# A change to a kernel

A Trainium2 kernel in Tile. Each change is traced through the code before it is run; then its result is given, and at the end why.

## The inputs

From the reference program:

~~~python
D_MODEL = 1024
BATCH = 1
SEQ = 512
DEPTH = 1
D_RNN = 1344
RNN_BLOCKS = 16
RNN_BLOCK_W = D_RNN // RNN_BLOCKS
RNN_CONV_W = 4
LRU_C = 8.0
N_HEADS = 16
N_KV = 4
HEAD_DIM = 64
GROUP = N_HEADS // N_KV
CMP_LEN = 32
CMP_STRIDE = 16
CMP_HIDDEN = 128
SEL_LEN = 64
N_SELECT = 16
WINDOW = 512
Q_BLOCK = 64
D_FF = 3 * D_MODEL
FFN_CONV_W = 3
EPS = 1e-6
NEG = -1e30
FORCE = 1e6
kernel_name = 'hybrid_rglru_nsa_convffn'
_drawn_inputs = setup_inputs
def setup_inputs(seed: int = 0) -> dict:
    key = jax.random.key(seed)
    k = jax.random.split(key, 28)
    def nrm(kk, shape, scale):
        return jax.random.normal(kk, shape, jnp.float32) * scale
    d, hd = D_MODEL, HEAD_DIM
    n_in = 2 * D_RNN + N_HEADS * hd + 6 * N_KV * hd + 3 * N_HEADS + 2 * d
    u = jax.random.uniform(k[9], (D_RNN,), jnp.float32, 0.9, 0.999)
    sg = u ** (1.0 / LRU_C)
    lam = jnp.log(sg) - jnp.log1p(-sg)
    return {
        'x': nrm(k[0], (BATCH, SEQ, d), 1.0),
        'norm1_g': 1.0 + nrm(k[1], (d,), 0.02),
        'w_in': nrm(k[2], (d, n_in), d ** -0.5),
        'rnn_conv_w': nrm(k[3], (RNN_CONV_W, D_RNN), RNN_CONV_W ** -0.5),
        'rnn_conv_b': nrm(k[4], (D_RNN,), 0.02),
        'rg_w_a': nrm(k[5], (RNN_BLOCKS, RNN_BLOCK_W, RNN_BLOCK_W), RNN_BLOCK_W ** -0.5),
        'rg_b_a': nrm(k[6], (D_RNN,), 0.02),
        'rg_w_x': nrm(k[7], (RNN_BLOCKS, RNN_BLOCK_W, RNN_BLOCK_W), RNN_BLOCK_W ** -0.5),
        'rg_b_x': nrm(k[8], (D_RNN,), 0.02),
        'lru_lambda': lam,
        'w_rnn_out': nrm(k[10], (D_RNN, d), D_RNN ** -0.5),
        'q_norm_g': 1.0 + nrm(k[11], (hd,), 0.02),
        'k_cmp_norm_g': 1.0 + nrm(k[12], (hd,), 0.02),
        'k_slc_norm_g': 1.0 + nrm(k[13], (hd,), 0.02),
        'k_win_norm_g': 1.0 + nrm(k[14], (hd,), 0.02),
        'cmp_pe_k': nrm(k[15], (CMP_LEN, hd), 0.1),
        'cmp_w1_k': nrm(k[16], (CMP_LEN * hd, CMP_HIDDEN), (CMP_LEN * hd) ** -0.5),
        'cmp_w2_k': nrm(k[17], (CMP_HIDDEN, hd), CMP_HIDDEN ** -0.5),
        'cmp_pe_v': nrm(k[18], (CMP_LEN, hd), 0.1),
        'cmp_w1_v': nrm(k[19], (CMP_LEN * hd, CMP_HIDDEN), (CMP_LEN * hd) ** -0.5),
        'cmp_w2_v': nrm(k[20], (CMP_HIDDEN, hd), CMP_HIDDEN ** -0.5),
        'w_attn_out': nrm(k[21], (N_HEADS * hd, d), (N_HEADS * hd) ** -0.5),
        'w_out': nrm(k[22], (d, d), d ** -0.5),
        'norm2_g': 1.0 + nrm(k[23], (d,), 0.02),
        'w_up': nrm(k[24], (d, 2 * D_FF), d ** -0.5),
        'ffn_conv_w': nrm(k[25], (FFN_CONV_W, 2 * D_FF), FFN_CONV_W ** -0.5),
        'ffn_conv_b': nrm(k[26], (2 * D_FF,), 0.02),
        'w_down': nrm(k[27], (D_FF, d), D_FF ** -0.5),
    }
def setup_inputs(seed=0):
    import zlib
    import numpy as np
    out = dict(_drawn_inputs(seed))
    spreads = {}
    factors = {'norm1_g': 6.662,
     'rg_b_a': 24.75,
     'rg_b_x': 8.0,
     'q_norm_g': 8.0,
     'k_cmp_norm_g': 50.155,
     'k_slc_norm_g': 8.0,
     'k_win_norm_g': 8.0,
     'cmp_pe_k': 8.0,
     'cmp_pe_v': 27.536,
     'norm2_g': 15.532,
     'ffn_conv_b': 15.375,
     'rnn_conv_b': 3.635}
    for name, (base, spread) in spreads.items():
        noise = np.random.default_rng([zlib.crc32(name.encode()), seed]).standard_normal(out[name].shape)
        drawn = base * np.exp(spread * noise) if base else spread * noise
        out[name] = jnp.asarray(drawn.astype(out[name].dtype))
    for name, factor in factors.items():
        out[name] = (out[name] * factor).astype(out[name].dtype)
    return out
~~~

## The kernel

This version passes the check below. Parts that the changes do not touch are left out, as marked.

~~~python
from contextlib import ExitStack
import numpy as np
import concourse.bass as bass
import concourse.tile as tile
from concourse import mybir
F32 = mybir.dt.float32
F32R = mybir.dt.float32r
I32 = mybir.dt.int32
AF = mybir.ActivationFunctionType
ALU = mybir.AluOpType
AX = mybir.AxisListType
PSUM = bass.MemoryType.PSUM
S = 512
D = 1024
D_RNN = 1344
D_FF = 3072
CH = 126
NCH = 11
NEG = -8e30
EPS = 1e-6
KO = D // 128
FC = D_FF // 128
P_G1, P_G2, P_KS, P_KW, P_KC, P_QG = 0, 8, 16, 17, 18, 19
P_CW, P_CB, P_BA, P_BX, P_LAM = 20, 64, 75, 86, 97
P_FW, P_FB = 108, 252
NP_ = 300
C_ID, C_ONE, C_MASK, C_CM, C_C01, C_BO, C_RM = 0, 128, 256, 768, 896, 1024, 1026
NC_ = 1030
def weight_plan():
    p = [("kc", 0, 1024), ("kc", 1, 1024), ("vc", 0, 1024), ("vc", 1, 1024)]
    p += [("w1k", 0, 1024), ("w1k", 1, 1024), ("ks", 0, 1024), ("kw", 0, 1024)]
    p += [("w1v", 0, 1024), ("w1v", 1, 1024), ("q", 0, 1024), ("q", 1, 1024), ("w2", 0, 192)]
    p += [("v0", 0, 912), ("v0", 1, 912), ("v0", 2, 608)]
    p += [("q", 2, 1024), ("q", 3, 1024), ("mga", 0, 1024), ("mga", 1, 1024)]
    p += [("ks", 1, 1024), ("kw", 1, 1024), ("v1", 0, 1024), ("v1", 1, 1024)]
    p += [("q", c, 1024) for c in range(4, 8)]
    p += [("mga", c, 1024) for c in range(2, 8)]
    p += [("ao", c, 1024) for c in range(8)]
    for b in range(3):
        for t in range(2 * b, min(2 * b + 2, 6)):
            for c in range(2 * t, min(2 * t + 2, NCH)):
                p.append(("rx", c, 1024))
            p.append(("rg", t, 1024 if t < 5 else 256))
        if b:
            p += [("rgate", c, 1024) for c in range(4 * b - 4, 4 * b)]
    p += [("rgate", c, 1024) for c in range(8, NCH)]
    for m in range(8):
        p += [("mgr", m, 1024), ("ro", 2 * m, 768), ("ro", 2 * m + 1, 640)]
    p += [("wo", c, 1024) for c in range(8)]
    for j in range(FC):
        p += [("up", j, 1024), ("up", FC + j, 1024)]
    p += [("dn", c, 1024) for c in range(24)]
    return p
PLAN = weight_plan()
WIDX = {(n, c): i for i, (n, c, _) in enumerate(PLAN)}
class Kern:
    def __init__(self, tc, nc, a, out, dbg=None):
        self.tc, self.nc, self.a, self.out = tc, nc, a, out
        self.dbg = dbg or {}
        self.wpos = 0
        self.wready = {}
    def _wprep(self, i):
        nc = self.nc
        name, c, n = PLAN[i]
        raw = self.wp.tile([128, 1024], F32, name="wraw", bufs=2)
        nc.sync.dma_start(raw[:, :n], self.a["w"][i, :, :n])
        hi = self.wp.tile([128, 1024], F32R, name="whi", bufs=3)
        lo = self.wp.tile([128, 1024], F32R, name="wlo", bufs=3)
        nc.scalar.copy(hi[:, :n], raw[:, :n])
        nc.vector.tensor_sub(lo[:, :n], raw[:, :n], hi[:, :n].bitcast(F32))
        self.wready[(name, c)] = (hi, lo)
    def w(self, name, c, ahead=1):
        i = WIDX[(name, c)]
        while self.wpos <= min(i + ahead, len(PLAN) - 1):
            self._wprep(self.wpos)
            self.wpos += 1
        return self.wready.pop((name, c))
    def mm3(self, ps, wt, cols, rhs, first, last):
        nc = self.nc
        wh, wl = wt
        xh, xl = rhs
        nc.tensor.matmul(ps, wh[:, cols], xh, start=first, stop=False)
        nc.tensor.matmul(ps, wh[:, cols], xl, start=False, stop=False)
        nc.tensor.matmul(ps, wl[:, cols], xh, start=False, stop=last)
    def proj(self, name, c, ps=None):
        wt = self.w(name, c)
        if ps is None:
            ps = self.ps.tile([128, S], F32, name="mm", bufs=self.mmb)
        for k in range(KO):
            self.mm3(ps, wt, slice(128 * k, 128 * k + 128), (self.xh[:, k], self.xl[:, k]), k == 0, k == KO - 1)
        return ps
    def split(self, hi, lo, src):
        self.nc.scalar.copy(hi, src)
        self.nc.vector.tensor_sub(lo, src, hi.bitcast(F32))
    def rsqrt(self, y, m, t):
        v = self.nc.vector
        v.tensor_scalar(y.bitcast(I32), m.bitcast(I32), -0.5, 1597463007.0, op0=ALU.mult, op1=ALU.add)
        for _ in range(3):
            v.tensor_mul(t, y, y)
            v.scalar_tensor_tensor(t, t, -0.5, m, ALU.mult, ALU.mult)
            v.scalar_tensor_tensor(y, t, 1.5, y, ALU.add, ALU.mult)
    def norm_in(self, k, x, gcol):
        nc = self.nc
        g = self.pp[:, gcol + k:gcol + k + 1]
        nc.scalar.activation(self.xh[:, k], x, AF.Copy, scale=g)
        nc.vector.scalar_tensor_tensor(self.xl[:, k], x, g, self.xh[:, k].bitcast(F32), ALU.mult, ALU.subtract)
    def norm_sq(self, k, x, msp, pool):
        nc = self.nc
        sq = pool.tile([128, S], F32, name="sq", bufs=2)
        sqh = pool.tile([128, S], F32R, name="sqh", bufs=2)
        sql = pool.tile([128, S], F32R, name="sql", bufs=2)
        nc.scalar.activation(sq, x, AF.Square)
        self.split(sqh, sql, sq)
        nc.tensor.matmul(msp, self.ones, sqh, start=(k == 0), stop=False)
        nc.tensor.matmul(msp, self.ones, sql, start=False, stop=(k == KO - 1))
    def norm_fin(self, msp, pool):
        nc = self.nc
        m = pool.tile([128, S], F32, name="sq", bufs=2)
        t = pool.tile([128, S], F32, name="sqt", bufs=1)
        nc.vector.tensor_scalar(m, msp, 1.0 / D, EPS, op0=ALU.mult, op1=ALU.add)
        self.rsqrt(self.rstd, m, t)
    def build(self):
        tc, nc, a = self.tc, self.nc, self.a
        tp = lambda name, **kw: tc.tile_pool(name=name, bufs=1, reuse_waits="tile", **kw)
        L = ExitStack()
        with L:
            self.cst = L.enter_context(tp("cst"))
            self.wp = L.enter_context(tp("wp"))
            xp = L.enter_context(tp("xp"))
            self.pp = self.cst.tile([128, NP_], F32, name="pp")
            self.cc = self.cst.tile([128, NC_], F32, name="cc")
            self.ones = self.cst.tile([128, 128], F32R, name="ones")
            self.rstd = self.cst.tile([128, S], F32, name="rstd")
            self.rstdt = self.cst.tile([128, 4], F32, name="rstdt")
# ... lines 135 to 138 left out
            self.xh = xp.tile([128, KO, S], F32R, name="xh")
            self.xl = xp.tile([128, KO, S], F32R, name="xl")
            R = ExitStack()
            with R:
                R2 = ExitStack()
                with R2:
                    with tp("psA", space=PSUM) as self.ps:
                        self.mmb = 2
                        with tp("at") as self.at:
                            with tp("ea1", side="right") as self.ea:
                                self.norm1()
                            with tp("ea2", side="right") as self.ea:
                                self.before_heads()
                            mgp = R.enter_context(tp("mgp", side="right"))
                            self.mga = mgp.tile([128, KO, S], F32, name="mga")
                            otp = R2.enter_context(tp("otp", side="right"))
                            self.ot = otp.tile([128, KO, S], F32, name="ot")
                            self.heads()
                    PB = ExitStack()
                    self.ps = PB.enter_context(tp("psB", space=PSUM))
                    self.mmb = 7
                    with tp("otl", side="right") as otl:
                        self.attn_out(otl)
                with tp("hgp", side="right") as hgp:
                    self.hgh = hgp.tile([128, NCH, S], F32R, name="hgh")
                    self.hgl = hgp.tile([128, NCH, S], F32R, name="hgl")
                    with tp("rnn") as self.rn:
                        self.rnn()
                    mdp = L.enter_context(tp("mdp"))
                    self.xn = mdp.tile([128, KO, S], F32, name="xn")
                    with tp("mrg") as self.mr:
                        self.mh = self.mr.tile([128, KO, S], F32R, name="mh")
                        self.ml = self.mr.tile([128, KO, S], F32R, name="ml")
                        self.merge()
                        self.w_out()
            with tp("ff") as self.ff:
                self.ffn()
            PB.close()
    def norm1(self):
        nc, a, at = self.nc, self.a, self.ea
        x = at.tile([128, KO, S], F32, name="x")
        msp = self.ps.tile([128, S], F32, name="misc")
        with self.tc.high_priority():
            for k in range(KO):
                nc.sync.dma_start(x[:, k], a["x"][:, k])
            for k in range(KO):
                self.norm_in(k, x[:, k], P_G1)
        for k in range(KO):
            self.norm_sq(k, x[:, k], msp, at)
        self.norm_fin(msp, at)
        pt = self.ps.tile([128, S], F32, name="T", bufs=2)
        for t in range(4):
            nc.tensor.transpose(pt[:, 128 * t:128 * t + 128], self.rstd[:, 128 * t:128 * t + 128], self.ident)
        nc.vector.tensor_copy(self.rstdt, pt.rearrange("p (t c) -> p t c", t=4)[:, :, 0])
        self.rstd2t = self.cst.tile([128, 4], F32, name="rstd2t")
        nc.vector.tensor_mul(self.rstd2t, self.rstdt, self.rstdt)
        nc.vector.tensor_scalar(self.rstd2t, self.rstd2t, 1.0 / 64, None, op0=ALU.mult)
    def before_heads(self):
        nc, at = self.nc, self.at
        self.gkq = self.cst.tile([128, 3], F32, name="gkq")
        nc.vector.tensor_scalar(self.gkq, self.pp[:, P_KS:P_KS + 3], self.pp[:, P_QG:P_QG + 1], None, op0=ALU.mult)
        self.G = at.tile([128, 4, 48], F32, name="G")
        self.kfull, self.kraw, self.qs, self.rq, self.V = {}, {}, {}, {}, {}
        self.compress_in("k")
        self.compress_in("v")
        self.compress_hid("k")
        self.k_pair(0)
        self.k_fin(0)
        self.k_fin(1)
        self.compress_hid("v")
        self.q_proj(0)
        self.q_proj(1)
        self.q_norm(0)
        self.compress_out()
        self.v_pair(0)
    def heads(self):
        fills = {0: [("q", 2)], 1: [("q", 3), ("qn", 1)], 2: [("mga", 0)], 3: [("mga", 1)],
                 4: [("k", 1), ("kf", 2)], 5: [("v", 1)], 6: [("q", 4)], 7: [("q", 5), ("qn", 2)],
                 8: [("kf", 3), ("q", 6)], 9: [("q", 7), ("qn", 3)],
                 10: [("mga", 2)], 11: [("mga", 3)], 12: [("mga", 4)], 13: [("mga", 5)],
                 14: [("mga", 6)], 15: [("mga", 7)]}
        for h in range(16):
            if h % 4 == 0:
                self.cmp_kv(h // 4)
            self.head(h, lambda h=h: [self.fill(*f) for f in fills[h]])
    def fill(self, kind, c):
        nc = self.nc
        if kind == "q":
            self.q_proj(c)
        elif kind == "qn":
            self.q_norm(c)
        elif kind == "k":
            self.k_pair(c)
        elif kind == "kf":
            self.k_fin(c)
        elif kind == "v":
            self.v_pair(c)
        else:
            ps = self.proj("mga", c)
            nc.vector.tensor_mul(self.mga[:, c], ps, self.rstd)
    def compress_in(self, kind):
        nc, at = self.nc, self.ea
        f = at.tile([128, 4, 8, 35], F32, name="cf", bufs=1)
        nc.sync.dma_start(f[:, :, :, 32:35], self.a["pe" + kind])
        for c in range(2):
            ps = self.proj(kind + "c", c)
            pv = ps.rearrange("p (q m s) -> p s m q", q=32, m=8, s=2)
            rv = self.rstd.rearrange("p (q m s) -> p s m q", q=32, m=8, s=2)
            for g in range(2):
# ... lines 248 to 251 left out
        ch = at.tile([128, 2, 4, 8, 35], F32R, name="ch" + kind, tag="ch", bufs=2)
# ... lines 253 to 256 left out
    def compress_hid(self, kind):
        nc, at = self.nc, self.ea
        ch = getattr(self, "ch" + kind)
        ps = self.ps.tile([128, 2, 4, 34], F32, name="mm", bufs=self.mmb)
# ... lines 261 to 270 left out
        t = at.tile([128, 4, 34], F32, name="ct", bufs=2)
        nc.scalar.copy(t, ps[:, 1])
        nc.vector.tensor_add(t, t, ps[:, 0])
        b = at.tile([128, 1], F32, name="cb", bufs=2)
        nc.vector.tensor_copy(b, t[:, 0, 32:33])
        hid = at.tile([128, 4, 32], F32, name="hid" + kind)
        nc.scalar.activation(hid, t[:, :, 0:32], AF.Gelu_apprx_tanh, bias=b)
        setattr(self, "hid" + kind, hid)
    def compress_out(self):
        nc, at, keep = self.nc, self.ea, self.at
        w2h, w2l = self.w("w2", 0)
        hk = at.tile([128, 2, 128], F32R, name="hk")
        self.split(hk[:, 0], hk[:, 1], self.hidk.rearrange("p g i -> p (g i)"))
        ps = self.ps.tile([128, 128], F32, name="mm", bufs=self.mmb)
        self.mm3(ps, (w2h, w2l), slice(0, 128), (hk[:, 0], hk[:, 1]), True, True)
        kc = at.tile([128, 128], F32, name="kcn")
        k2 = at.tile([128, 128], F32, name="kc2")
        y = at.tile([128, 128], F32, name="kcy")
        t = at.tile([128, 128], F32, name="kct")
        nc.scalar.copy(kc, ps)
        nc.scalar.activation(k2, ps, AF.Square)
        ms = self.ps.tile([128, 128], F32, name="T", bufs=2)
        nc.tensor.matmul(ms, self.cc[:, C_ONE:C_ONE + 128], k2, start=True, stop=True)
        nc.vector.tensor_scalar(k2, ms, 1.0 / 128, EPS, op0=ALU.mult, op1=ALU.add)
        self.rsqrt(y, k2, t)
        nc.vector.scalar_tensor_tensor(kc, kc, self.gkq[:, 2:3], y, ALU.mult, ALU.mult)
        self.kcs = keep.tile([128, 4, 2, 32], F32R, name="kcs")
        kv = kc.rearrange("p (g i) -> p g i", g=4)
        self.split(self.kcs[:, :, 0], self.kcs[:, :, 1], kv)
        hv = at.tile([128, 4, 4, 32], F32R, name="hv")
        hvl = at.tile([128, 4, 4, 32], F32R, name="hvl")
        for r in range(4):
            nc.scalar.copy(hv[:, :, r], self.hidv)
            nc.vector.tensor_sub(hvl[:, :, r], self.hidv, hv[:, :, r].bitcast(F32))
        self.vc2 = []
        for g in range(4):
            ps = self.ps.tile([128, 64], F32, name="mm", bufs=self.mmb)
            lh = hv[:, g].rearrange("p r i -> p (r i)")
            ll = hvl[:, g].rearrange("p r i -> p (r i)")
            nc.tensor.matmul(ps, lh, w2h[:, 128:192], start=True, stop=False)
            nc.tensor.matmul(ps, lh, w2l[:, 128:192], start=False, stop=False)
            nc.tensor.matmul(ps, ll, w2h[:, 128:192], start=False, stop=True)
            v2 = keep.tile([128, 2, 64], F32R, name=f"vc2{g}")
            self.split(v2[:, 0], v2[:, 1], ps)
            self.vc2.append(v2)
    def head_ms(self, ps, tag):
        nc, at = self.nc, self.at
        sq = at.tile([128, S], F32, name="hsq", bufs=1)
        nc.scalar.activation(sq, ps, AF.Square)
        ms = self.ps.tile([128, 4, 2], F32, name="misc")
        for t in range(4):
            nc.tensor.matmul(ms[:, t], sq[:, 128 * t:128 * t + 128], self.cc[:, C_BO:C_BO + 2], start=True, stop=True)
        return ms
    def head_rms(self, dst, msb, n, post):
        nc, at = self.nc, self.at
        bc = lambda t: t.rearrange("p (t o) -> p t o", o=1).to_broadcast([128, 4, n])
        y = at.tile([128, 4, n], F32, name="rmy", bufs=2)
        t = at.tile([128, 4, n], F32, name="rmt", bufs=2)
        nc.vector.tensor_tensor(msb, msb, bc(self.rstd2t), ALU.mult)
        nc.vector.tensor_scalar(msb, msb, EPS, None, op0=ALU.add)
        self.rsqrt(y, msb, t)
        nc.vector.scalar_tensor_tensor(dst, y, post, bc(self.rstdt), ALU.mult, ALU.mult)
    def k_pair(self, p):
        nc, at = self.nc, self.at
        raws = []
        msb = at.tile([128, 4, 4], F32, name="kms", bufs=2)
        for x, name in enumerate(("ks", "kw")):
            ps = self.proj(name, p)
            raw = at.tile([128, S], F32, name="kraw", bufs=2)
            ms = self.head_ms(ps, "k")
            nc.scalar.copy(raw, ps)
            nc.vector.tensor_copy(msb[:, :, 2 * x:2 * x + 2], ms)
            raws.append(raw)
        rk = at.tile([128, 4, 4], F32, name="rk", bufs=2)
        self.head_rms(rk, msb, 4, 1.0)
        for x in range(2):
            pb = self.ps.tile([128, S], F32, name="T", bufs=2)
            for t in range(4):
                e = at.tile([128, 2, 64], F32, name="rke", bufs=2)
                nc.vector.tensor_copy(e, rk[:, t, 2 * x:2 * x + 2].rearrange("p (g o) -> p g o", o=1).to_broadcast([128, 2, 64]))
                nc.tensor.transpose(pb[:, 128 * t:128 * t + 128], e.rearrange("p g o -> p (g o)"), self.ident)
            nc.vector.scalar_tensor_tensor(raws[x], raws[x], self.gkq[:, x:x + 1], pb, ALU.mult, ALU.mult)
        self.kraw[p] = raws
    def k_fin(self, g):
        nc, at = self.nc, self.at
        kh = at.tile([128, 2, S], F32R, name="kh", bufs=2)
        kl = at.tile([128, 2, S], F32R, name="kl", bufs=2)
        self.kfull[g] = (kh, kl)
        i = slice(64 * (g % 2), 64 * (g % 2) + 64)
        o = slice(64 - i.start, 128 - i.start)
        for x, raw in enumerate(self.kraw[g // 2]):
            nc.scalar.copy(kh[i, x], raw[i])
            nc.vector.tensor_sub(kl[i, x], raw[i], kh[i, x].bitcast(F32))
            nc.scalar.copy(kh[o, x], kh[i, x].bitcast(F32))
            nc.vector.tensor_copy(kl[o, x], kl[i, x].bitcast(F32))
    def q_proj(self, c):
        nc, at = self.nc, self.at
        ps = self.proj("q", c)
        ms = self.head_ms(ps, "q")
        if c % 2 == 0:
            self.qms = at.tile([128, 4, 4], F32, name="qms", bufs=2)
        nc.vector.tensor_copy(self.qms[:, :, 2 * (c % 2):2 * (c % 2) + 2], ms)
        for g in range(2):
            q = at.tile([128, S], F32R, name="qs", bufs=6)
# ... lines 375 to 379 left out
    def q_norm(self, g):
        rq = self.at.tile([128, 4, 4], F32, name="rq", bufs=2)
        self.head_rms(rq, self.qms, 4, 0.125)
        self.rq[g] = rq
    def v_pair(self, p):
        nc, at = self.nc, self.at
        n, kk = (304, 3) if p == 0 else (256, 4)
        ws = [self.w(f"v{p}", j, ahead=0) for j in range(-(-KO // kk))]
        for t in range(4):
            ps = self.ps.tile([128, n], F32, name="mm", bufs=self.mmb)
            for k in range(KO):
                wh, wl = ws[k // kk]
                col = slice(n * (k % kk), n * (k % kk) + n)
                tok = slice(128 * t, 128 * t + 128)
                nc.tensor.matmul(ps, self.xh[:, k, tok], wh[:, col], start=(k == 0), stop=False)
                nc.tensor.matmul(ps, self.xh[:, k, tok], wl[:, col], start=False, stop=False)
                nc.tensor.matmul(ps, self.xl[:, k, tok], wh[:, col], start=False, stop=(k == KO - 1))
            rs = self.rstdt[:, t:t + 1]
            v = at.tile([128, 4, 128], F32R, name="v", bufs=8)
            pv = ps[:, 0:256].rearrange("p (a d) -> p a d", a=4)
            nc.scalar.activation(v[:, :, 0:64], pv, AF.Copy, scale=rs)
            nc.vector.scalar_tensor_tensor(v[:, :, 64:128], pv, rs, v[:, :, 0:64].bitcast(F32), ALU.mult, ALU.subtract)
            self.V[(p, t)] = v
            if p == 0:
                nc.scalar.activation(self.G[:, t], ps[:, 256:304], AF.Sigmoid, scale=rs)
    def cmp_kv(self, g):
        nc, at = self.nc, self.at
        s = at.tile([128, 4, 4, 32], F32, name="cs", bufs=1)
        lo = at.tile([128, 4, 4, 32], F32, name="cl", bufs=1)
        cm = self.cc[:, C_CM:C_CM + 128].rearrange("p (o t i) -> p o t i", o=1, t=4)
        c01 = self.cc[:, C_C01:C_C01 + 128].rearrange("p (t i) -> p t i", t=4)
        for r2 in range(2):
            ps = self.ps.tile([128, 2, 4, 64], F32, name="S", bufs=2)
            for r in range(2):
                q = self.qs[4 * g + 2 * r2 + r]
                for t in range(4):
                    nc.tensor.matmul(ps[:, r, t], q[:, 128 * t:128 * t + 128],
                                     self.kcs[:, g].rearrange("p s i -> p (s i)"), start=True, stop=True)
            hh = slice(2 * r2, 2 * r2 + 2)
            nc.vector.tensor_copy(lo[:, hh], ps[:, :, :, 32:64])
            for r in range(2):
                nc.vector.tensor_tensor(s[:, 2 * r2 + r], ps[:, r, :, 0:32], lo[:, 2 * r2 + r], ALU.add)
        for r in range(4):
            nc.vector.tensor_tensor(s[:, r], s[:, r], cm[:, 0], ALU.add)
        s3 = s.rearrange("p r t i -> p (r t) i")
        l3 = lo.rearrange("p r t i -> p (r t) i")
        m = at.tile([128, 16], F32, name="cmx", bufs=2)
        nc.vector.tensor_reduce(m, s3, axis=AX.X, op=ALU.max)
        b16 = lambda t: t.rearrange("p (a o) -> p a o", o=1).to_broadcast([128, 16, 32])
        rqt = at.tile([128, 4, 4], F32, name="rqt", bufs=2)
        nc.vector.tensor_copy(rqt, self.rq[g].rearrange("p t r -> p r t"))
        nc.vector.tensor_tensor(s3, s3, b16(m), ALU.subtract)
        nc.vector.tensor_tensor(s3, s3, b16(rqt.rearrange("p r t -> p (r t)")), ALU.mult)
        nc.scalar.activation(s3, s3, AF.Exp)
        sm = at.tile([128, 16], F32, name="csm", bufs=2)
        nc.vector.tensor_reduce(sm, s3, axis=AX.X, op=ALU.add)
        nc.vector.reciprocal(sm, sm)
        gv = self.G.rearrange("p t (h x) -> p x h t", x=3)[:, 0, 4 * g:4 * g + 4]
        sm3 = sm.rearrange("p (r t) -> p r t", r=4)
        nc.vector.tensor_tensor(sm3, sm3, gv, ALU.mult)
        for r in range(4):
            nc.vector.tensor_tensor(s[:, r], s[:, r], c01, ALU.mult)
        p = at.tile([128, 4, 4, 32], F32, name="cl", bufs=1)
        nc.vector.tensor_tensor(p.rearrange("p t r i -> p r t i"), s,
                                sm.rearrange("p (r t o) -> p r t o", r=4, o=1).to_broadcast([128, 4, 4, 32]), ALU.mult)
        T = self.ps.tile([128, S], F32, name="T", bufs=2)
        for t in range(4):
            nc.tensor.transpose(T[:, 128 * t:128 * t + 128], p[:, t].rearrange("p r i -> p (r i)"), self.ident)
        ph = at.tile([128, S], F32R, name="cph", bufs=1)
        pl = at.tile([128, S], F32R, name="cpl", bufs=1)
        self.split(ph, pl, T)
        self.pc = (ph, pl)
        rm = self.cc[:, C_RM:C_RM + 4].rearrange("p (r o) -> p r o", o=1).to_broadcast([128, 4, 64])
        self.vcp = at.tile([128, 4, 128], F32R, name="vcp", bufs=1)
        for k in range(2):
            nc.vector.tensor_tensor(self.vcp[:, :, 64 * k:64 * k + 64],
                                    self.vc2[g][:, k:k + 1].bitcast(F32).to_broadcast([128, 4, 64]), rm, ALU.mult)
    def head(self, h, fill):
        nc, at = self.nc, self.at
        g, p = h // 4, h // 8
        q = self.qs[h]
        kh, kl = self.kfull[g]
        mx = at.tile([128, 2, 4], F32, name="mx", bufs=2)
        sm = at.tile([128, 2, 4], F32, name="sm", bufs=2)
        bs = at.tile([128, 2, 4], F32, name="bs", bufs=2)
        s = {}
        for i in range(4):
            n = 128 * (i + 1)
            for x in range(2):
                s[i, x] = at.tile([128, n], F32, name=f"s{i}", bufs=3)
            qt = q[:, 128 * i:128 * i + 128]
            mask = self.cc[:, C_MASK + 384 - 128 * i:C_MASK + 512]
            for xs in ([slice(0, 2)] if i < 2 else [slice(0, 1), slice(1, 2)]):
                w = xs.stop - xs.start
                ps = self.ps.tile([128, w, n], F32, name="S", bufs=2)
                nc.tensor.matmul(ps, qt, kh[:, xs, 0:n], start=True, stop=False)
                nc.tensor.matmul(ps, qt, kl[:, xs, 0:n], start=False, stop=True)
                for x in range(xs.start, xs.stop):
                    nc.vector.tensor_tensor_reduce(s[i, x], ps[:, x - xs.start], mask, 1.0, -3e38, ALU.add, ALU.max,
                                                   mx[:, x, i:i + 1])
        rq = self.rq[g][:, :, h % 4:h % 4 + 1]
        for x in range(2):
            nc.vector.scalar_tensor_tensor(bs[:, x], mx[:, x], -1.0, rq.rearrange("p t o -> p (t o)"), ALU.mult, ALU.mult)
        for i in range(4):
            for x in range(2):
                nc.scalar.activation(s[i, x], s[i, x], AF.Exp, bias=bs[:, x, i:i + 1], scale=rq[:, i],
                                     accum_out=sm[:, x, i:i + 1])
        nc.vector.reciprocal(sm, sm)
        gv = self.G.rearrange("p t (h x) -> p h x t", x=3)[:, h, 1:3]
        nc.vector.tensor_tensor(sm, sm, gv, ALU.mult)
        for i in range(4):
            for x in range(2):
                nc.vector.tensor_scalar(s[i, x], s[i, x], sm[:, x, i:i + 1], None, op0=ALU.mult)
        fill()
        O = self.ps.tile([128, S], F32, name="O", bufs=1)
        first = [True]
        def pv(lhsT, rhs, q0, last=False):
            for n, r in enumerate(rhs):
                nc.tensor.matmul(O[:, q0:S], lhsT, r, start=first[0], stop=(last and n == 1))
                first[0] = False
        pv(self.vcp[:, h % 4], self.pc, 0)
        banks = [[(0, 0)], [(0, 1), (0, 3)], [(1, 0)], [(1, 1), (1, 3)], [(0, 2), (1, 2)]]
        for bi, bank in enumerate(banks):
            T = self.ps.tile([128, S], F32, name="T", bufs=2)
            off = 0
            for x, j in bank:
                for i in range(j, 4):
                    nc.tensor.transpose(T[:, off:off + 128], s[i, x][:, 128 * j:128 * j + 128], self.ident)
                    off += 128
            th = at.tile([128, S], F32R, name="pth", bufs=4)
            tl = at.tile([128, S], F32R, name="ptl", bufs=4)
            self.split(th, tl, T)
            off = 0
            for x, j in bank:
                n = S - 128 * j
                pv(self.V[(p, j)][:, 2 * x + g % 2], (th[:, off:off + n], tl[:, off:off + n]), 128 * j,
                   last=(bi == 4 and x == 1))
                off += n
        o = slice(64 * (h % 2), 64 * (h % 2) + 64)
        t = at.tile([128, S], F32, name="ol", bufs=1)
        nc.scalar.copy(t[0:64], O[64:128])
        nc.vector.tensor_tensor(self.ot[o, h // 2], O[0:64], t[0:64], ALU.add)
    def attn_out(self, otl):
        nc = self.nc
        oh = otl.tile([128, KO, S], F32R, name="oh")
        ol = otl.tile([128, KO, S], F32R, name="ol")
        for k in range(KO):
            self.split(oh[:, k], ol[:, k], self.ot[:, k])
        for k in range(KO):
            nc.scalar.activation(self.mga[:, k], self.mga[:, k], AF.Sigmoid)
        for m in range(8):
            wt = self.w("ao", m)
            ps = self.ps.tile([128, S], F32, name="mm", bufs=self.mmb)
            for k in range(KO):
                self.mm3(ps, wt, slice(128 * k, 128 * k + 128), (oh[:, k], ol[:, k]), k == 0, k == KO - 1)
            nc.vector.tensor_mul(self.mga[:, m], ps, self.mga[:, m])
    def lru_c8(self):
        nc, rn = self.nc, self.rn
        lam = self.pp[:, P_LAM:P_LAM + NCH]
        c8 = rn.tile([128, NCH], F32, name="c8")
        t = rn.tile([128, NCH], F32, name="lt")
        y = rn.tile([128, NCH], F32, name="ly")
        s = rn.tile([128, NCH], F32, name="ls")
        v = nc.vector
        v.tensor_scalar(t, lam, -1.0, None, op0=ALU.mult)
        v.tensor_tensor(t, t, lam, ALU.max)
        nc.scalar.activation(y, t, AF.Exp, scale=-1.0)
        v.tensor_scalar(t, y, 2.0, None, op0=ALU.add)
        v.reciprocal(t, t)
        v.tensor_mul(s, y, t)
        v.tensor_mul(t, s, s)
        v.tensor_scalar(y, t, 2.0 / 19, 2.0 / 17, op0=ALU.mult, op1=ALU.add)
        for n in range(15, 0, -2):
            v.tensor_mul(y, y, t)
            v.tensor_scalar(y, y, 2.0 / n, None, op0=ALU.add)
        v.tensor_mul(y, y, s)
        v.tensor_scalar(t, lam, 0.0, None, op0=ALU.min)
        v.tensor_sub(t, t, y)
        v.tensor_scalar(c8, t, 8.0, None, op0=ALU.mult)
        return c8
    def rnn(self):
        nc, rn = self.nc, self.rn
        pc = lambda base, c: self.pp[:, base + c:base + c + 1]
        c8 = self.lru_c8()
        hs = {}
        def rx(c):
            ps = self.proj("rx", c)
            u = rn.tile([128, S + 3], F32, name="u", bufs=2)
            nc.gpsimd.memset(u[:, 0:3], 0.0)
            nc.vector.tensor_mul(u[:, 3:], ps, self.rstd)
            xc = rn.tile([128, S], F32, name="xc", bufs=4)
            nc.scalar.activation(xc, u[:, 3:], AF.Identity, bias=pc(P_CB, c), scale=pc(P_CW, 3 * NCH + c))
            for j in range(3):
                nc.vector.scalar_tensor_tensor(xc, u[:, j:j + S], pc(P_CW, j * NCH + c), xc, ALU.mult, ALU.add)
            xch = rn.tile([128, S], F32R, name="xch", bufs=3)
            xcl = rn.tile([128, S], F32R, name="xcl", bufs=3)
            self.split(xch, xcl, xc)
            return xc, xch, xcl
        def gates(t, xs):
            wt = self.w("rg", t)
            n = len(xs)
            res = []
            for o in range(n):
                c = 2 * t + o
                pss = []
                for gi in range(2):
                    ps = self.ps.tile([128, S], F32, name="mm", bufs=self.mmb)
                    for i in range(n):
                        b = (gi * n + o) * n + i
                        self.mm3(ps, wt, slice(128 * b, 128 * b + 128), xs[i][1:], i == 0, i == n - 1)
                    pss.append(ps)
                r = rn.tile([128, S], F32, name="r", bufs=6)
                iv = rn.tile([128, S], F32, name="iv", bufs=6)
                nc.scalar.activation(r, pss[0], AF.Sigmoid, bias=pc(P_BA, c))
                nc.scalar.activation(iv, pss[1], AF.Sigmoid, bias=pc(P_BX, c))
                nc.vector.tensor_mul(iv, iv, xs[o][0])
                res.append((c, r, iv))
            return res
        def scan(batch):
            av, tm = {}, {}
            for c, r, iv in batch:
                av[c] = rn.tile([128, S], F32, name="a", bufs=4)
                nc.scalar.activation(av[c], r, AF.Exp, scale=c8[:, c:c + 1])
                nc.scalar.activation(r, r, AF.Tanh, scale=c8[:, c:c + 1])
                tm[c] = rn.tile([128, S], F32, name="tm", bufs=4)
                nc.vector.tensor_mul(tm[c], av[c], av[c])
                nc.vector.scalar_tensor_tensor(tm[c], tm[c], 1.0, r, ALU.add, ALU.mult)
            for c, r, iv in batch:
                nc.scalar.activation(tm[c], tm[c], AF.Sqrt, scale=-1.0)
                nc.vector.tensor_mul(iv, iv, tm[c])
                nc.vector.tensor_tensor_scan(tm[c], av[c], iv, 0.0, ALU.mult, ALU.add)
                hs[c] = tm[c]
        def rgate(cs):
            gs = {}
            for c in cs:
                ps = self.proj("rgate", c)
                gs[c] = rn.tile([128, S], F32, name="g", bufs=2)
                nc.vector.tensor_mul(gs[c], ps, self.rstd)
                nc.scalar.activation(gs[c], gs[c], AF.Gelu_apprx_tanh)
                nc.vector.tensor_mul(gs[c], gs[c], hs[c])
                self.split(self.hgh[:, c], self.hgl[:, c], gs[c])
        for b in range(3):
            batch = []
            for t in range(2 * b, min(2 * b + 2, 6)):
                xs = [rx(c) for c in range(2 * t, min(2 * t + 2, NCH))]
                batch += gates(t, xs)
            if b:
                rgate(range(4 * b - 4, 4 * b))
            scan(batch)
        rgate(range(8, NCH))
    def merge(self):
        nc, mr = self.nc, self.mr
        for m in range(8):
            pg = self.proj("mgr", m)
            ws = [self.w("ro", 2 * m), self.w("ro", 2 * m + 1)]
            sg = mr.tile([128, S], F32, name="sg", bufs=3)
            nc.vector.tensor_mul(sg, pg, self.rstd)
            nc.scalar.activation(sg, sg, AF.Sigmoid)
            ps = self.ps.tile([128, S], F32, name="mm", bufs=self.mmb)
            for c in range(NCH):
                kk = c % 6
                self.mm3(ps, ws[c // 6], slice(128 * kk, 128 * kk + 128), (self.hgh[:, c], self.hgl[:, c]),
                         c == 0, c == NCH - 1)
            nc.vector.tensor_mul(sg, ps, sg)
            nc.vector.tensor_add(sg, sg, self.mga[:, m])
            self.split(self.mh[:, m], self.ml[:, m], sg)
    def w_out(self):
        nc, mr = self.nc, self.mr
        msp = self.ps.tile([128, S], F32, name="misc")
        for m in range(8):
            wt = self.w("wo", m)
            ps = self.ps.tile([128, S], F32, name="mm", bufs=self.mmb)
            for k in range(KO):
                self.mm3(ps, wt, slice(128 * k, 128 * k + 128), (self.mh[:, k], self.ml[:, k]), k == 0, k == KO - 1)
            xr = mr.tile([128, S], F32, name="xr", bufs=2)
# ... lines 655 to 661 left out
    def ffn(self):
        nc, ff = self.nc, self.ff
        fh = ff.tile([128, FC, S], F32R, name="fh")
        fl = ff.tile([128, FC, S], F32R, name="fl")
        pc = lambda base, c: self.pp[:, base + c:base + c + 1]
        nu = 2 * FC
        def up(c):
            ps = self.proj("up", c)
            u = ff.tile([128, S + 2], F32, name="u", bufs=2)
            nc.gpsimd.memset(u[:, 0:2], 0.0)
            nc.vector.tensor_mul(u[:, 2:], ps, self.rstd)
            y = ff.tile([128, S], F32, name="y", bufs=4)
            nc.scalar.activation(y, u[:, 2:], AF.Identity, bias=pc(P_FB, c), scale=pc(P_FW, 2 * nu + c))
            for j in range(2):
                nc.vector.scalar_tensor_tensor(y, u[:, j:j + S], pc(P_FW, j * nu + c), y, ALU.mult, ALU.add)
            return y
# ... lines 678 to 683 left out
        for m in range(8):
            ps = self.ps.tile([128, S], F32, name="mm", bufs=self.mmb)
# ... lines 686 to 690 left out
            o = ff.tile([128, S], F32, name="y", bufs=4)
            nc.vector.tensor_add(o, ps, self.xn[:, m])
            nc.sync.dma_start(self.out[:, m], o)
def lay_out(i):
# ... lines 695 to 702 left out
    def kmaj(w):
        return w.reshape(-1, 128, w.shape[1]).transpose(1, 0, 2)
    chans = [slice(CH * c, min(CH * c + CH, D_RNN)) for c in range(NCH)]
    def pad_cols(w):
        z = np.zeros((w.shape[0], 128), f)
        z[:, :w.shape[1]] = w
        return z
# ... lines 710 to 712 left out
    def gate_block(w, co, ci):
        z = np.zeros((128, 128), f)
        for n in range(16):
            a0, a1 = max(84 * n, chans[ci].start), min(84 * n + 84, chans[ci].stop)
            b0, b1 = max(84 * n, chans[co].start), min(84 * n + 84, chans[co].stop)
            if a0 < a1 and b0 < b1:
                z[a0 - chans[ci].start:a1 - chans[ci].start, b0 - chans[co].start:b1 - chans[co].start] = \
                    w[n, a0 - 84 * n:a1 - 84 * n, b0 - 84 * n:b1 - 84 * n]
        return z
    W = np.zeros((len(PLAN), 128, 1024), f)
# ... lines 723 to 725 left out
        elif n in ("q", "kc", "vc", "ks", "kw", "mgr", "mga"):
# ... lines 727 to 733 left out
        elif n in ("w1k", "w1v"):
# ... lines 735 to 757 left out
    for col, n in ((P_KS, "k_slc_norm_g"), (P_KW, "k_win_norm_g"), (P_KC, "k_cmp_norm_g"), (P_QG, "q_norm_g")):
        pp[:, col] = np.tile(np.asarray(i[n]), 2)
# ... lines 760 to 784 left out
    def pe_pad(pe):
        p = np.asarray(pe).reshape(2, 8, 2, 64).transpose(2, 3, 1, 0).reshape(128, 1, 8, 2)
        z = np.zeros((128, 4, 8, 3), f)
        z[..., :2] = p
        return z
# ... lines 790 to 793 left out
def kernel(**inputs):
# ... lines 795 to 798 left out
    aps = {k: nc.dram_tensor("in_" + k, v.shape, mybir.dt.from_np(v.dtype), kind="ExternalInput").ap()
           for k, v in arrays.items()}
    out = nc.dram_tensor("out_0", (128, KO, S), F32, kind="ExternalOutput").ap()
# ... lines 802 to 807 left out
~~~

## The check

Each version is built for the chip and then run in the instruction-level simulator with its race detector on. The run must end, and the outputs must be finite and agree with the reference within bounds. A version can fail by a data race, a semaphore race, a deadlock, NaN or inf, wrong values, a read of memory that it has not written, or a refusal by the build. The simulator fills memory that was never written with NaN and refuses most reads of bytes that still belong to an earlier tile. Tile gives a tile its slot at its first write; tiles of one tag take their slots in the order in which the code first writes them, while other ready work may be reordered; a deadlock over slots is found when the kernel is built. The race detector takes semaphore waits and drains, with what follows from them, as order. Queue order serves between TensorE's matmuls and transposes, except in the row-tile case below; on another engine it does not order a compute instruction's write after an earlier compute instruction's read, whatever the distance. It also counts as data races, when nothing orders them, two engines on one PSUM bank and 32-partition quadrant, reads included; two matmuls from different row tiles of one tiling mode into one bank and quadrant; and two Pool instructions in which different Q7 cores both read or both write the same 16 partitions, the cores being counted from each operand's start partition. A wait on an engine's compute instruction covers its earlier compute instructions. Most reads of SBUF or PSUM bytes last written under another tensor's name are refused, padding included.

## Change 1, to the kernel above

~~~diff
--- before.py
+++ after.py
@@ -26,24 +26,28 @@
 NP_ = 300
 C_ID, C_ONE, C_MASK, C_CM, C_C01, C_BO, C_RM = 0, 128, 256, 768, 896, 1024, 1026
 NC_ = 1030
+FILLS = {0: [("q", 2)], 1: [("q", 3), ("qn", 1)], 2: [("q", 4)], 3: [("k", 1)], 4: [("q", 5), ("qn", 2), ("kf", 2)],
+         5: [("v", 1)], 6: [("kf", 3), ("q", 6)], 7: [("mga", 0)], 8: [("q", 7), ("qn", 3)]}
+FILLS.update({h: [("mga", h - 8)] for h in range(9, 16)})
+RNN_STEPS = [("rx", 0), ("rx", 1), ("rx", 2), ("rg", 0), ("rx", 3), ("rx", 4), ("rg", 1), ("scan", 0),
+             ("rx", 5), ("rgate", 0), ("rx", 6), ("rg", 2), ("rgate", 1), ("rx", 7), ("rgate", 2), ("rx", 8), ("rg", 3),
+             ("scan", 1), ("rgate", 3), ("rx", 9), ("rgate", 4), ("rx", 10), ("rg", 4), ("rgate", 5), ("rg", 5),
+             ("scan", 2), ("rgate", 6), ("rgate", 7), ("rgate", 8), ("rgate", 9), ("rgate", 10)]
 def weight_plan():
     p = [("kc", 0, 1024), ("kc", 1, 1024), ("vc", 0, 1024), ("vc", 1, 1024)]
     p += [("w1k", 0, 1024), ("w1k", 1, 1024), ("ks", 0, 1024), ("kw", 0, 1024)]
     p += [("w1v", 0, 1024), ("w1v", 1, 1024), ("q", 0, 1024), ("q", 1, 1024), ("w2", 0, 192)]
     p += [("v0", 0, 912), ("v0", 1, 912), ("v0", 2, 608)]
-    p += [("q", 2, 1024), ("q", 3, 1024), ("mga", 0, 1024), ("mga", 1, 1024)]
-    p += [("ks", 1, 1024), ("kw", 1, 1024), ("v1", 0, 1024), ("v1", 1, 1024)]
-    p += [("q", c, 1024) for c in range(4, 8)]
-    p += [("mga", c, 1024) for c in range(2, 8)]
+    for h in range(16):
+        for k, c in FILLS[h]:
+            if k == "k":
+                p += [("ks", c, 1024), ("kw", c, 1024)]
+            elif k == "v":
+                p += [("v1", 0, 1024), ("v1", 1, 1024)]
+            elif k in ("q", "mga"):
+                p.append((k, c, 1024))
     p += [("ao", c, 1024) for c in range(8)]
-    for b in range(3):
-        for t in range(2 * b, min(2 * b + 2, 6)):
-            for c in range(2 * t, min(2 * t + 2, NCH)):
-                p.append(("rx", c, 1024))
-            p.append(("rg", t, 1024 if t < 5 else 256))
-        if b:
-            p += [("rgate", c, 1024) for c in range(4 * b - 4, 4 * b)]
-    p += [("rgate", c, 1024) for c in range(8, NCH)]
+    p += [(k, c, 256 if (k, c) == ("rg", 5) else 1024) for k, c in RNN_STEPS if k != "scan"]
     for m in range(8):
         p += [("mgr", m, 1024), ("ro", 2 * m, 768), ("ro", 2 * m + 1, 640)]
     p += [("wo", c, 1024) for c in range(8)]
@@ -142,17 +146,19 @@
             with R:
                 R2 = ExitStack()
                 with R2:
-                    with tp("psA", space=PSUM) as self.ps:
-                        self.mmb = 2
-                        with tp("at") as self.at:
+                    with tp("at") as self.at:
+                        with tp("psE", space=PSUM) as self.ps:
+                            self.mmb = 5
                             with tp("ea1", side="right") as self.ea:
                                 self.norm1()
                             with tp("ea2", side="right") as self.ea:
                                 self.before_heads()
-                            mgp = R.enter_context(tp("mgp", side="right"))
-                            self.mga = mgp.tile([128, KO, S], F32, name="mga")
-                            otp = R2.enter_context(tp("otp", side="right"))
-                            self.ot = otp.tile([128, KO, S], F32, name="ot")
+                        mgp = R.enter_context(tp("mgp", side="right"))
+                        self.mga = mgp.tile([128, KO, S], F32, name="mga")
+                        otp = R2.enter_context(tp("otp", side="right"))
+                        self.ot = otp.tile([128, KO, S], F32, name="ot")
+                        with tp("psA", space=PSUM) as self.ps:
+                            self.mmb = 2
                             self.heads()
                     PB = ExitStack()
                     self.ps = PB.enter_context(tp("psB", space=PSUM))
@@ -212,15 +218,19 @@
         self.compress_out()
         self.v_pair(0)
     def heads(self):
-        fills = {0: [("q", 2)], 1: [("q", 3), ("qn", 1)], 2: [("mga", 0)], 3: [("mga", 1)],
-                 4: [("k", 1), ("kf", 2)], 5: [("v", 1)], 6: [("q", 4)], 7: [("q", 5), ("qn", 2)],
-                 8: [("kf", 3), ("q", 6)], 9: [("q", 7), ("qn", 3)],
-                 10: [("mga", 2)], 11: [("mga", 3)], 12: [("mga", 4)], 13: [("mga", 5)],
-                 14: [("mga", 6)], 15: [("mga", 7)]}
+        fills = FILLS
         for h in range(16):
+            if h == 0:
+                st = self.scores(0)
+            nx = None
+            if h + 1 < 16:
+                nx = self.scores(h + 1)
             if h % 4 == 0:
                 self.cmp_kv(h // 4)
-            self.head(h, lambda h=h: [self.fill(*f) for f in fills[h]])
+            for f in fills[h]:
+                self.fill(*f)
+            self.attend(h, st)
+            st = nx
     def fill(self, kind, c):
         nc = self.nc
         if kind == "q":
@@ -317,7 +327,7 @@
         nc, at = self.nc, self.at
         sq = at.tile([128, S], F32, name="hsq", bufs=1)
         nc.scalar.activation(sq, ps, AF.Square)
-        ms = self.ps.tile([128, 4, 2], F32, name="misc")
+        ms = self.ps.tile([128, 4, 2], F32, name="T", bufs=2)
         for t in range(4):
             nc.tensor.matmul(ms[:, t], sq[:, 128 * t:128 * t + 128], self.cc[:, C_BO:C_BO + 2], start=True, stop=True)
         return ms
@@ -346,7 +356,7 @@
         for x in range(2):
             pb = self.ps.tile([128, S], F32, name="T", bufs=2)
             for t in range(4):
-                e = at.tile([128, 2, 64], F32, name="rke", bufs=2)
+                e = at.tile([128, 2, 64], F32, name="rke", bufs=1)
                 nc.vector.tensor_copy(e, rk[:, t, 2 * x:2 * x + 2].rearrange("p (g o) -> p g o", o=1).to_broadcast([128, 2, 64]))
                 nc.tensor.transpose(pb[:, 128 * t:128 * t + 128], e.rearrange("p g o -> p (g o)"), self.ident)
             nc.vector.scalar_tensor_tensor(raws[x], raws[x], self.gkq[:, x:x + 1], pb, ALU.mult, ALU.mult)
@@ -420,7 +430,7 @@
             for r in range(2):
                 nc.vector.tensor_tensor(s[:, 2 * r2 + r], ps[:, r, :, 0:32], lo[:, 2 * r2 + r], ALU.add)
         for r in range(4):
-            nc.vector.tensor_tensor(s[:, r], s[:, r], cm[:, 0], ALU.add)
+            nc.gpsimd.tensor_tensor(s[:, r], s[:, r], cm[:, 0], ALU.add)
         s3 = s.rearrange("p r t i -> p (r t) i")
         l3 = lo.rearrange("p r t i -> p (r t) i")
         m = at.tile([128, 16], F32, name="cmx", bufs=2)
@@ -428,8 +438,8 @@
         b16 = lambda t: t.rearrange("p (a o) -> p a o", o=1).to_broadcast([128, 16, 32])
         rqt = at.tile([128, 4, 4], F32, name="rqt", bufs=2)
         nc.vector.tensor_copy(rqt, self.rq[g].rearrange("p t r -> p r t"))
-        nc.vector.tensor_tensor(s3, s3, b16(m), ALU.subtract)
-        nc.vector.tensor_tensor(s3, s3, b16(rqt.rearrange("p r t -> p (r t)")), ALU.mult)
+        nc.gpsimd.tensor_tensor(s3, s3, b16(m), ALU.subtract)
+        nc.gpsimd.tensor_tensor(s3, s3, b16(rqt.rearrange("p r t -> p (r t)")), ALU.mult)
         nc.scalar.activation(s3, s3, AF.Exp)
         sm = at.tile([128, 16], F32, name="csm", bufs=2)
         nc.vector.tensor_reduce(sm, s3, axis=AX.X, op=ALU.add)
@@ -438,7 +448,7 @@
         sm3 = sm.rearrange("p (r t) -> p r t", r=4)
         nc.vector.tensor_tensor(sm3, sm3, gv, ALU.mult)
         for r in range(4):
-            nc.vector.tensor_tensor(s[:, r], s[:, r], c01, ALU.mult)
+            nc.gpsimd.tensor_tensor(s[:, r], s[:, r], c01, ALU.mult)
         p = at.tile([128, 4, 4, 32], F32, name="cl", bufs=1)
         nc.vector.tensor_tensor(p.rearrange("p t r i -> p r t i"), s,
                                 sm.rearrange("p (r t o) -> p r t o", r=4, o=1).to_broadcast([128, 4, 4, 32]), ALU.mult)
@@ -454,7 +464,7 @@
         for k in range(2):
             nc.vector.tensor_tensor(self.vcp[:, :, 64 * k:64 * k + 64],
                                     self.vc2[g][:, k:k + 1].bitcast(F32).to_broadcast([128, 4, 64]), rm, ALU.mult)
-    def head(self, h, fill):
+    def scores(self, h):
         nc, at = self.nc, self.at
         g, p = h // 4, h // 8
         q = self.qs[h]
@@ -466,7 +476,7 @@
         for i in range(4):
             n = 128 * (i + 1)
             for x in range(2):
-                s[i, x] = at.tile([128, n], F32, name=f"s{i}", bufs=3)
+                s[i, x] = at.tile([128, n], F32, name=f"s{i}", bufs=4)
             qt = q[:, 128 * i:128 * i + 128]
             mask = self.cc[:, C_MASK + 384 - 128 * i:C_MASK + 512]
             for xs in ([slice(0, 2)] if i < 2 else [slice(0, 1), slice(1, 2)]):
@@ -489,15 +499,17 @@
         nc.vector.tensor_tensor(sm, sm, gv, ALU.mult)
         for i in range(4):
             for x in range(2):
-                nc.vector.tensor_scalar(s[i, x], s[i, x], sm[:, x, i:i + 1], None, op0=ALU.mult)
-        fill()
-        O = self.ps.tile([128, S], F32, name="O", bufs=1)
+                nc.any.tensor_scalar(s[i, x], s[i, x], sm[:, x, i:i + 1], None, op0=ALU.mult)
+        return s
+    def attend(self, h, s):
+        nc, at = self.nc, self.at
+        g, p = h // 4, h // 8
+        O = self.ps.tile([128, S], F32, name="O", bufs=2)
         first = [True]
         def pv(lhsT, rhs, q0, last=False):
             for n, r in enumerate(rhs):
                 nc.tensor.matmul(O[:, q0:S], lhsT, r, start=first[0], stop=(last and n == 1))
                 first[0] = False
-        pv(self.vcp[:, h % 4], self.pc, 0)
         banks = [[(0, 0)], [(0, 1), (0, 3)], [(1, 0)], [(1, 1), (1, 3)], [(0, 2), (1, 2)]]
         for bi, bank in enumerate(banks):
             T = self.ps.tile([128, S], F32, name="T", bufs=2)
@@ -512,9 +524,9 @@
             off = 0
             for x, j in bank:
                 n = S - 128 * j
-                pv(self.V[(p, j)][:, 2 * x + g % 2], (th[:, off:off + n], tl[:, off:off + n]), 128 * j,
-                   last=(bi == 4 and x == 1))
+                pv(self.V[(p, j)][:, 2 * x + g % 2], (th[:, off:off + n], tl[:, off:off + n]), 128 * j)
                 off += n
+        pv(self.vcp[:, h % 4], self.pc, 0, last=True)
         o = slice(64 * (h % 2), 64 * (h % 2) + 64)
         t = at.tile([128, S], F32, name="ol", bufs=1)
         nc.scalar.copy(t[0:64], O[64:128])
@@ -561,18 +573,18 @@
         nc, rn = self.nc, self.rn
         pc = lambda base, c: self.pp[:, base + c:base + c + 1]
         c8 = self.lru_c8()
-        hs = {}
+        hs, hc = {}, {}
         def rx(c):
             ps = self.proj("rx", c)
             u = rn.tile([128, S + 3], F32, name="u", bufs=2)
             nc.gpsimd.memset(u[:, 0:3], 0.0)
             nc.vector.tensor_mul(u[:, 3:], ps, self.rstd)
-            xc = rn.tile([128, S], F32, name="xc", bufs=4)
+            xc = rn.tile([128, S], F32, name="xc", bufs=5)
             nc.scalar.activation(xc, u[:, 3:], AF.Identity, bias=pc(P_CB, c), scale=pc(P_CW, 3 * NCH + c))
             for j in range(3):
                 nc.vector.scalar_tensor_tensor(xc, u[:, j:j + S], pc(P_CW, j * NCH + c), xc, ALU.mult, ALU.add)
-            xch = rn.tile([128, S], F32R, name="xch", bufs=3)
-            xcl = rn.tile([128, S], F32R, name="xcl", bufs=3)
+            xch = rn.tile([128, S], F32R, name="xch", bufs=4)
+            xcl = rn.tile([128, S], F32R, name="xcl", bufs=4)
             self.split(xch, xcl, xc)
             return xc, xch, xcl
         def gates(t, xs):
@@ -608,7 +620,7 @@
                 nc.scalar.activation(tm[c], tm[c], AF.Sqrt, scale=-1.0)
                 nc.vector.tensor_mul(iv, iv, tm[c])
                 nc.vector.tensor_tensor_scan(tm[c], av[c], iv, 0.0, ALU.mult, ALU.add)
-                hs[c] = tm[c]
+                hc[c] = tm[c]
         def rgate(cs):
             gs = {}
             for c in cs:
@@ -616,17 +628,19 @@
                 gs[c] = rn.tile([128, S], F32, name="g", bufs=2)
                 nc.vector.tensor_mul(gs[c], ps, self.rstd)
                 nc.scalar.activation(gs[c], gs[c], AF.Gelu_apprx_tanh)
-                nc.vector.tensor_mul(gs[c], gs[c], hs[c])
+                nc.vector.tensor_mul(gs[c], gs[c], hc[c])
                 self.split(self.hgh[:, c], self.hgl[:, c], gs[c])
-        for b in range(3):
-            batch = []
-            for t in range(2 * b, min(2 * b + 2, 6)):
-                xs = [rx(c) for c in range(2 * t, min(2 * t + 2, NCH))]
-                batch += gates(t, xs)
-            if b:
-                rgate(range(4 * b - 4, 4 * b))
-            scan(batch)
-        rgate(range(8, NCH))
+        xs = {}
+        for step in RNN_STEPS:
+            kind, n = step
+            if kind == "rx":
+                xs[n] = rx(n)
+            elif kind == "rg":
+                hs[n] = gates(n, [xs[c] for c in range(2 * n, min(2 * n + 2, NCH))])
+            elif kind == "scan":
+                scan(sum((hs[t] for t in range(2 * n, 2 * n + 2)), []))
+            else:
+                rgate([n])
     def merge(self):
         nc, mr = self.nc, self.mr
         for m in range(8):
~~~

### Trace

1. Hunks in order.
- `FILLS`, `RNN_STEPS`, `weight_plan`: new weight order.
- `build`: `at` opens outside; `psE` (`mmb` 5) precedes `psA` (`mmb` 2).
- `heads`: scores run one head ahead.
- `head_ms`: tag `misc` becomes `T`. `rke` goes from 2 slots to 1.
- `cmp_kv`: five kinds of op in place on `s` move partly to `gpsimd`.
- `scores`/`attend`: `s{i}` 3 to 4 slots, `nc.any` scaling, `O` 1 to 2 slots, the `vcp` product last.
- `rnn`: `xc` 5, `xch`/`xcl` 4 slots; the step list; `hs` now holds gate results, `hc` the scans.

2. Does consumption follow the plan? Heads: q2, q3, q4, ks1, kw1, q5, v1 (two), q6, mga0, q7, mga1 to mga7. The loop over `fills[h]` calls in that order, and `qn`/`kf` take no weight. At v1, `ahead=0` and two pairs are held out of three `whi` slots. All eight `mga` columns appear before `attn_out` reads them. The RNN plan is `RNN_STEPS` without the scans, with `rg` 5 at 256 columns: for t=5, n=1, so b is 0 and 1, 2*128 = 256. The orders agree.

3. Is anything read before it is made in the head pipeline? h=0: `scores(0)`, `scores(1)`, `cmp_kv(0)`, q2, `attend(0)`. qs 0 to 3, `kfull[0]`, `rq[0]` and `G` come from `before_heads`. h=1: `scores(2)`, then q3 and qn1, giving `rq[1]`. h=3: `scores(4)` needs qs4 (h=0), `kfull[1]`, `rq[1]`: present. h=7: `scores(8)` needs qs8 (h=2), `kfull[2]` and `rq[2]` (h=4). h=11: `scores(12)` needs qs12 and `kfull[3]` (h=6), `rq[3]` (h=8). h=15: `nx` is None. Each `qms` is taken by its own `qn` before the next even c replaces the name. All present.

4. Slots with later readers? `qs`, 6 slots: qs6/7 take qs0/1 after `scores(1)` and `cmp_kv(0)`; q4 at h=2 takes qs2/3 after `scores(3)`, which precedes the fills; q5 at h=4 takes qs4/5 after `cmp_kv(1)`; q6 at h=6 takes qs6/7 after `scores(7)`; q7 at h=8 takes qs8/9 after `scores(9)` and `cmp_kv(2)`. `kh`: kf2 at h=4 replaces group 0, last read by `scores(3)`; kf3 at h=6 replaces group 1 after `scores(7)`. `kraw` pair 1 is written at h=3, after `k_fin(1)`. `rq[2]` replaces `rq[0]`, `rq[3]` replaces `rq[1]` at h=8, after `scores(7)` and `cmp_kv(1)`. `s{i}` has two per head and four slots: `scores(2)` follows `attend(0)`. `vcp`, `cph`, `cpl` (1 slot) are rewritten at h=4 after `attend(3)`. `v` needs 8 and has 8. Every earlier reader stands earlier in the code, so no wait points forward.

5. PSUM banks. `psE`: mm 5 + misc 1 (`norm1`) + T 2 = 8. `psA`: mm 2 + T 2 + S 2 + O 2 = 8, since `head_ms` no longer asks for `misc`. `psB`: mm 7 + misc 1. Lines of compress_in, compress_hid and q_proj are left out and not judged. In `k_pair` each `ms` is copied to `msb` before `pb` is written, so two T slots suffice.

6. Does `O` still accumulate rightly? The Trainium skill's PSUM page says a first matmul clears the bank's bits and later ones add where set. The first is now bank (0,0), j=0, so `O[:, 0:S]` with `start=first[0]` covers all 512 columns. Later parts use 128*j to S without start. `pv(self.vcp..., last=True)` is the final pair and stops at n==1. The sum is the same set of terms. Sound.

7. SBUF near the limit? Heads phase in bytes, tiles padded to 32. cst: 1216+4128+512+2048+3*32 = 8000. wp 32768, xp 32768, right side `mga`+`ot` 32768. at: G 768, hsq 2048, kraw 4096, rke 512, kh+kl 16384, qs 12288, v 16384, kcs 1024, vc2 2048, cs+cl 4096, cph+cpl 4096, vcp 2048, s 4*5120 = 20480, pth+ptl 16384, ol 2048: 104704. Small ones: nine tags at 128 and three at 64: 1344. Total 8000+98304+106048 = 212352, against about 208 KiB. It fits by about 500 bytes on printed lines; the left-out lines of build and q_proj are not counted.

8. RNN space: 73536 + mgp 16384 + hgp 45056 = 134976. rn: 256 + u 4160 + xc 10240 + xch/xcl 16384 + r/iv 24576 + a/tm 16384 + g 4096 = 76096. Total 211072; about 1,750 spare.

9. Are the Pool operands legal? `s`, `cm`, `c01`, `m`, `rqt` are all SBUF, fp32; nothing is in PSUM. The PSUM reads (`lo`, the `ps` add) stay on vector. All start at partition 0, so each Q7 core keeps its 16 partitions. The subtract, multiply and Exp form true dependences that Tile turns into waits. A masked row has max -8e30, the difference is 0 and Exp is 1, then `c01` zeroes it, as before.

10. `nc.any.tensor_scalar(... sm[:, x, i:i+1], None, op0=ALU.mult)`: fp32 SBUF with a [128,1] scalar; it may land on vector or scalar, and ScalarE takes a per-partition scale. Its input and `sm` are written before. No objection found.

11. `rnn` inputs. rx0, rx1, rx2, rg0, rx3, rx4, rg1, rx5, rx6, rg2, rx7, rx8, rg3, rx9, rx10, rg4, rg5. At rx4 the live ones are 2, 3, 4; rx6: 4, 5, 6; rx10: 8, 9, 10. Four `xch` and five `xc` suffice. `scan(2)` sums hs[4] and hs[5], giving c 8, 9, 10. `rgate(c)` reads `hc[c]`: rgate 3 after scan 0, rgate 4 after scan 1, rgate 8 after scan 2.

12. `tm`, 4 slots: can it deadlock? scan 0 fills four. Before scan 1 only rgate 0, 1, 2 are written, so tm4, tm5, tm6 get slots and tm7 must wait for tm3, whose reader `rgate(3)` stands after scan 1 in the code. Is this a cycle? `rgate(3)` needs its weight (order after rg3, whose readers do not touch tm7), an `mm` bank (rg3's banks are drained by sigmoids into r6/iv6 and r7/iv7, slots of scan 0's tiles), a `g` slot (rgate 1's) and `hc[3]`. None depends on tm7. Only later tm first writes are held in order behind tm7; other ready work may be reordered, so rgate 3 goes ahead and frees tm3. In scan 2, tm8 and tm9 use tm4 and tm5 (rgate 4, 5 before), and tm10 waits for tm6, freed by rgate 6, again independent: its `g`, weight and bank come from rgate 4 or 5 and rg4. r10 uses r4's slot, freed by scan 1 work that does not need tm7. No cycle closes.

13. `rke` with 1 slot: the copy of t+1 waits for the transpose of t, and each `e` has no later reader. Pools: `psA` closes, then `at`, then `psB` opens; right-side nesting is unchanged.

14. Weighing: no certain fault. The nearest dangers are tm7 waiting on a later-written reader, the margin of about 500 bytes of SBUF, and the `nc.any` lowering. The riskiest new access is tm7's first write, closed by `nc.vector.tensor_mul(gs[c], gs[c], hc[c])` for c=3 being free of scan 1. The forecast is that the version passes.

Verdict before the run: it passes the check (chance of passing: 77 in 100).

### Result

The version passed the check.

## Why change 1 passed

A near version deadlocked:

~~~text
DeadlockException: Deadlock detected!
Tile vcp_1942 (needed by I-1943, InstTensorTensor from kernel.py::465) is waiting for a slot of tag 'vcp' (without tag= or offset=, a tile's tag is its name) of pool 'at' (bufs=1); all of that tag's slots are held by vcp_1101.
Tile s0_992 (needed by I-997, InstCustomDveAnt from kernel.py::488) is waiting for a slot of tag 's0' (without tag= or offset=, a tile's tag is its name) of pool 'at' (bufs=3); all of that tag's slots are held by s0_934, s0_935, s0_991.
[cut]
~~~

From that version to this one:

~~~diff
--- before.py
+++ after.py
@@ -357,5 +357,5 @@
             pb = self.ps.tile([128, S], F32, name="T", bufs=2)
             for t in range(4):
-                e = at.tile([128, 2, 64], F32, name="rke", bufs=2)
+                e = at.tile([128, 2, 64], F32, name="rke", bufs=1)
                 nc.vector.tensor_copy(e, rk[:, t, 2 * x:2 * x + 2].rearrange("p (g o) -> p g o", o=1).to_broadcast([128, 2, 64]))
                 nc.tensor.transpose(pb[:, 128 * t:128 * t + 128], e.rearrange("p g o -> p (g o)"), self.ident)
@@ -477,5 +477,5 @@
             n = 128 * (i + 1)
             for x in range(2):
-                s[i, x] = at.tile([128, n], F32, name=f"s{i}", bufs=3)
+                s[i, x] = at.tile([128, n], F32, name=f"s{i}", bufs=4)
             qt = q[:, 128 * i:128 * i + 128]
             mask = self.cc[:, C_MASK + 384 - 128 * i:C_MASK + 512]
~~~

The weakest place is the lookahead: `nx = self.scores(h + 1)` is written before `self.attend(h, st)`, whose transposes are the last readers of head h's `s{i}` tiles. Each head makes two tiles per tag, so two heads hold four. The line that keeps it right is `name=f"s{i}", bufs=4`.

With 3, `s0_934` and `s0_935` (likely head 0) and `s0_991` fill the tag and `s0_992` waits, as the message says. The rest of the cycle is cut from the message; likely it runs so. The unread score tiles of head 1 hold the two "S" banks, since `tensor_tensor_reduce` has nowhere to write. `cmp_kv` then gets no "S" bank and never first writes its "T". By the rule stated under the check, tiles of one tag are first written in code order, so the "T" tiles of `attend(0)` stand behind it, and the slots of `s0_934` and `s0_935` are never freed. `vcp_1942` waiting on `vcp_1101` is likely a consequence: its slot frees only through later `attend` reads.

With 4, `scores(1)` takes the free pair, and `scores(2)` takes slots whose readers, in `attend(0)`, stand earlier. Halving `rke` gives no slot to `s0`; it returns 512 of the 5120 bytes added, likely for space (not run).

On a chip. No chip run of this version is shown, and a pass in the simulator leaves that open.

The trace in hindsight. The forecast was right. Step 4 decided it: "two per head and four slots: scores(2) follows attend(0)". It did not follow what three slots would do, and step 14 ranked `tm7` above this place. Recounted, step 7's 212352 bytes of about 208 KiB and step 8's 211072 hold. The pass settles the doubts of step 14: space, including the left-out lines that step 7 could not count; the wait of `tm7` on `rgate(3)`, closed in step 12 by reordering; and the `nc.any` scaling. Step 5 left compress_in, compress_hid and q_proj unjudged. Step 9's masked values rest on the left-out `lay_out`.

To carry over. When a change writes the next iteration's tiles before the last readers of the current ones, count the tiles of each tag live across both against `bufs`, and check whether those readers need another tag whose order puts them behind the blocked work.
